# A change to a kernel

A Trainium2 kernel in Tile. Each change is traced through the code before it is run; then its result is given, and at the end why.

## The inputs

From the reference program:

~~~python
D_MODEL = 2048
BATCH = 1
SEQ = 256
DEPTH = 1
MEM_LEN = 256
D_FF = 5632
CONV_CH = 1536
CONV_WIDTH = 31
MLA_HEADS = 12
Q_LORA = 512
KV_LORA = 512
QK_NOPE = 128
QK_ROPE = 64
QK_DIM = QK_NOPE + QK_ROPE
V_HEAD = 128
MEM_HEADS = 4
MEM_HEAD_DIM = 256
N_BRANCH = 3
ROPE_THETA = 10000.0
EPS = 1e-6
Q_BLOCK = 128
IN_SIZES = (2 * CONV_CH, Q_LORA, KV_LORA, QK_ROPE, MEM_HEADS * MEM_HEAD_DIM, N_BRANCH * D_MODEL)
IN_COLS = 2 * CONV_CH + Q_LORA + KV_LORA + QK_ROPE + MEM_HEADS * MEM_HEAD_DIM + N_BRANCH * D_MODEL
kernel_name = "hybrid_gated_conformer_mla_memory_layer"
_first_inputs = setup_inputs
~~~

The reference program's inputs, by name, type and shape:

~~~text
x: float32 [1, 256, 2048]
mem: float32 [1, 256, 2048]
positions: int32 [1, 256]
g_ffn1: float32 [1, 2048]
w_ffn1_gu: float32 [1, 2048, 11264]
w_ffn1_down: float32 [1, 5632, 2048]
g_mix: float32 [1, 2048]
w_in: float32 [1, 2048, 11328]
b_gate: float32 [1, 6144]
conv_w: float32 [1, 31, 1536]
conv_b: float32 [1, 1536]
conv_ln_g: float32 [1, 1536]
conv_ln_b: float32 [1, 1536]
w_conv_out: float32 [1, 1536, 2048]
g_q_a: float32 [1, 512]
w_uq: float32 [1, 512, 2304]
g_kv_a: float32 [1, 512]
w_ukv: float32 [1, 512, 3072]
g_qnorm: float32 [1, 192]
g_knorm: float32 [1, 192]
w_mla_out: float32 [1, 1536, 2048]
g_mem: float32 [1, 2048]
w_mem_kv: float32 [1, 2048, 2048]
g_mqnorm: float32 [1, 256]
g_mknorm: float32 [1, 256]
w_mem_out: float32 [1, 1024, 2048]
w_out: float32 [1, 2048, 2048]
g_ffn2: float32 [1, 2048]
w_ffn2_gu: float32 [1, 2048, 11264]
w_ffn2_down: float32 [1, 5632, 2048]
~~~

## The kernel

This version passes the check below. Parts that the changes do not touch are left out, as marked.

~~~python
import heapq
import math
from contextlib import ExitStack
import numpy as np
import concourse.bass as bass
import concourse.tile as tile
from concourse import mybir
from concourse._compat import with_exitstack
from concourse.masks import make_identity
F32 = mybir.dt.float32
F32R = mybir.dt.float32r
I32 = mybir.dt.int32
AF = mybir.ActivationFunctionType
ALU = mybir.AluOpType
AX = mybir.AxisListType
P = 128
D = 2048
S = 256
D_FF = 5632
CONV_CH = 1536
CONV_W = 31
HEADS = 12
QK_NOPE = 128
QK_ROPE = 64
QK_DIM = 192
MEM_HEADS = 4
MEM_HD = 256
LORA = 512
EPS = 1e-6
ROPE_THETA = 10000.0
CB = 512
NCB = D // CB
PAD = CONV_W - 1
IN_CONV = 0
IN_CQ = 2 * CONV_CH
IN_CKV = IN_CQ + LORA
IN_KPE = IN_CKV + LORA
IN_MQ = IN_KPE + QK_ROPE
IN_GATE = IN_MQ + MEM_HEADS * MEM_HD
MASKED = -1.0e30
MAGIC = float(1.5 * 2.0 ** 23)
NB_GEN = 25
PAIRS = D // (2 * P)
HALF = D_FF // (4 * P)
SEVEN = (0, 2, 4)
N7 = len(SEVEN)
FFN_PLACES = [("raw", 8192)] * 3 + [("h", 8192)] * 3 + [("l", 8192)] * 3 + [("t", 6144), ("th", 6144), ("tl", 6144)]
def split_const(value, widths):
    parts, rest = [], value
    for w in widths:
        e = math.floor(math.log2(abs(rest)))
        q = 2.0 ** (e - w + 1)
        part = math.floor(rest / q) * q
        parts.append(float(part))
        rest -= part
    parts.append(float(np.float32(rest)))
    return parts
def inv_freqs():
    return (ROPE_THETA ** (-np.arange(0, QK_ROPE, 2) / QK_ROPE)).astype(np.float32)
class Layer:
    def __init__(self, ctx, tc, d, out):
        self.tc, self.nc, self.d, self.out = tc, tc.nc, d, out
        pool = lambda **kw: ctx.enter_context(tc.tile_pool(**kw))
# ... lines 64 to 68 left out
        self.mp = pool(name="mp", bufs=4, space=bass.MemoryType.PSUM)
        self.n = 0
        self.slots = self.rings = self.place_of_g = None
# ... lines 72 to 76 left out
    def ffn_stage(self):
        names = [t for t, _ in FFN_PLACES]
        order = {t: [i for i, n in enumerate(names) if n == t] for t in dict.fromkeys(names)}
        if self.rings is not None:
            for t, w in (("raw", "raw"), ("h", "wh"), ("l", "wl")):
                last = {i: -1 for i in order[t]}
                for age, j in enumerate(self.rings[w]):
                    if self.where[j] in last:
                        last[self.where[j]] = age
                order[t].sort(key=last.get)
        self.places([n for _, n in FFN_PLACES])
        self.rings, self.place_of_g = order, None
    def mix_stage(self):
        sizes, at, self.where = [], {}, {}
# ... lines 91 to 106 left out
    def places(self, sizes):
        if self.slots is not None:
            self.slots.close()
        self.slots = ExitStack()
        self.pools = [self.slots.enter_context(self.tc.tile_pool(name=self.nm("p"), bufs=1)) for _ in sizes]
    def at(self, i, shape, dt, name):
        return self.pools[i].tile([P] + list(shape), dt, tag="p", name=self.nm(name))
    def slot(self, tag, shape, dt, name=None):
        ring = self.rings[tag]
        i = ring.pop(0)
        ring.append(i)
        return self.at(i, shape, dt, name or tag)
    def gen2(self, at, shape, dt=F32, name="g"):
        return self.at(self.place_of_g[at], shape, dt, name)
    def nm(self, s):
        self.n += 1
        return f"{s}_{self.n}"
    def gen(self, shape, dt=F32, name="g"):
        return self.gp.tile([P] + list(shape), dt, tag="gen", name=self.nm(name))
    def const(self, shape, dt=F32, name="c"):
        n = self.nm(name)
        return self.cst.tile(shape, dt, tag=n, name=n)
    def small(self, shape, name="st"):
        return self.sp.tile([P] + list(shape), F32, tag="small", bufs=24, name=self.nm(name))
    def acc(self):
        return self.accp.tile([P, CB], F32, tag="acc", name=self.nm("acc"))
    def misc(self):
        return self.mp.tile([P, CB], F32, tag="misc", name=self.nm("misc"))
    def junk(self):
        return self.sp.tile([P, CB], F32, tag="junk", bufs=2, name=self.nm("junk"))
    def defer(self, chunks, fn):
        self.n += 1
        heapq.heappush(self.due, (self.clock + chunks, self.n, fn))
    def tick(self, chunks):
        self.clock += chunks
        while self.due and self.due[0][0] <= self.clock:
            heapq.heappop(self.due)[2]()
    def until(self, ready):
        while not ready():
            heapq.heappop(self.due)[2]()
    def flush(self):
        self.until(lambda: not self.due)
    def pinned(self, ins, pin=False):
        return self.tc.keep_in_program_order(ins) if pin or self.pin else ins
    def chunk(self, W, k0, kk, c0, N):
        nc = self.nc
        raw = self.slot("raw", [kk, N], F32)
        nc.sync.dma_start(out=raw, in_=W[k0 * P:(k0 + kk) * P, c0:c0 + N].rearrange("(k p) c -> p k c", p=P))
        wh = self.slot("wh", [kk, N], F32R)
        self.pinned(nc.scalar.copy(wh, raw))
        wl = self.slot("wl", [kk, N], F32R)
        self.pinned(nc.vector.tensor_tensor(out=wl, in0=raw, in1=wh.bitcast(F32), op=ALU.subtract))
        return wh, wl
    def linear(self, W, c0, N, xT, nk, ahead=()):
        nc = self.nc
        ps = [self.acc()[:, :N] for _ in range(2)]
        step = max(2, 1024 // N)
        ahead = list(ahead)
        for k0 in range(0, nk, step):
            kk = min(step, nk - k0)
            wh, wl = ahead.pop(0) if ahead else self.chunk(W, k0, kk, c0, N)
            for j in range(kk):
                kt = k0 + j
                xh, xl = xT(kt)
                st, sp = kt == 0, kt == nk - 1
                for tt in range(2):
                    t = slice(tt * P, tt * P + P)
                    nc.tensor.matmul(ps[tt], xh[:, t], wh[:, j, :], start=st, stop=False)
                    nc.tensor.matmul(ps[tt], xl[:, t], wh[:, j, :], start=False, stop=False)
                    nc.tensor.matmul(ps[tt], xh[:, t], wl[:, j, :], start=False, stop=sp)
            self.tick(kk * N / 1024.0)
        return ps
    def rsqrt_mean(self, ss, n, dim, out=None):
        gp = self.nc.gpsimd
        v = self.small([n], "v")
        gp.tensor_scalar(out=v, in0=ss, scalar1=1.0 / dim, scalar2=EPS, op0=ALU.mult, op1=ALU.add)
        r = self.small([n], "r") if out is None else out
        gp.tensor_tensor(out=r, in0=v, in1=self.mhalf[:, :n], op=ALU.pow)
        return r
    def sumsq(self, acc_ap, src, scale=1.0, pin=False):
        j = self.junk()
        shp = src.shape
        n = 1
        for s in shp[1:]:
            n *= s
        self.pinned(self.nc.scalar.activation(out=j[:, :n], in_=src, func=AF.Square, scale=scale,
                                              accum_out=acc_ap), pin)
    def split_from(self, h, l, src, scale=None):
        nc = self.nc
        if scale is None:
            self.pinned(nc.scalar.copy(h, src))
            self.pinned(nc.vector.tensor_tensor(out=l, in0=src, in1=h.bitcast(F32), op=ALU.subtract))
        else:
            self.pinned(nc.scalar.activation(out=h, in_=src, func=AF.Identity, scale=scale))
            self.pinned(nc.vector.scalar_tensor_tensor(out=l, in0=src, scalar=scale, in1=h.bitcast(F32),
                                                       op0=ALU.mult, op1=ALU.subtract))
    def block_T(self, src, gain, delay=0.0, step=0.0):
        nc = self.nc
        t = {"left": 2}
        def piece(j0):
            if j0 == 0:
                t["h"] = self.gen([4, S], F32R, "tH")
                t["l"] = self.gen([4, S], F32R, "tL")
            h, l = t["h"], t["l"]
            ps = self.misc().rearrange("p (j t) -> p j t", j=2)
            for j in range(2):
                for tt in range(2):
                    nc.tensor.transpose(ps[:, j, tt * P:(tt + 1) * P],
                                        src[:, tt, (j0 + j) * P:(j0 + j + 1) * P], self.ident)
            g0 = gain(j0)
            if g0 is None or isinstance(g0, float):
                self.split_from(h[:, j0:j0 + 2, :], l[:, j0:j0 + 2, :], ps, g0)
            else:
                for j in range(2):
                    self.split_from(h[:, j0 + j, :], l[:, j0 + j, :], ps[:, j, :], gain(j0 + j))
            t["left"] -= 1
        for i in range(2):
            if delay + i * step > 0:
                self.defer(delay + i * step, lambda i=i: piece(2 * i))
            else:
                piece(2 * i)
        return t
    def xT_fn(self, blocks):
        def get(kt):
            t = blocks[kt // 4]
            self.until(lambda: t["left"] < 2 - kt % 4 // 2)
            return t["h"][:, kt % 4, :], t["l"][:, kt % 4, :]
        return get
    def stats(self, xs, dim, delay, step=1.0, pin=False, t=None):
        t = {} if t is None else t
        ss = self.small([2, len(xs)], "ss")
        def one(c):
            for tt in range(2):
                self.sumsq(ss[:, tt, c:c + 1], xs[c][:, tt], pin=pin)
        def last():
            t["r"] = self.finish_stats(ss, dim)
        for c in range(len(xs)):
            self.defer(delay + step * c, lambda c=c: one(c))
        self.defer(delay + step * len(xs), last)
        return t
    def get(self, t, key="r"):
        self.until(lambda: key in t)
        return t[key]
    def setup(self):
        nc, d = self.nc, self.d
        self.ident = self.const([P, P], name="ident")
        make_identity(nc, self.ident)
        self.mhalf = self.const([P, 16], name="mhalf")
        nc.gpsimd.memset(self.mhalf, -0.5)
    def load_gains(self, rows, name, eng):
        st, total, spans = self.load_rows(rows, eng)
        return self.turn_rows(st, total, spans, name)
    def load_rows(self, rows, eng):
        total = sum(r.shape[0] // P for r in rows)
        st = self.gen([CB], F32, "rows")
        o, spans = 0, []
        for r in rows:
            n = r.shape[0] // P
            eng.dma_start(out=st[o:o + n, :P], in_=r.rearrange("(n p) -> n p", p=P))
            spans.append((o, n))
            o += n
        return st, total, spans
    def turn_rows(self, st, total, spans, name):
        nc = self.nc
        ps = self.misc()
        self.pinned(nc.tensor.transpose(ps[:, :total], st[:total, :P], self.ident[:total, :total]), name == "gains")
        cols = self.const([P, total], name=name)
        nc.scalar.copy(cols, ps[:, :total])
        return [cols[:, a:a + n] for a, n in spans]
    def load_mixer(self):
        nc, d = self.nc, self.d
        self.rows = self.load_rows(
            [d["g_mix"], d["g_ffn2"], d["conv_ln_g"], d["conv_ln_b"], d["conv_b"], d["g_q_a"],
             d["g_kv_a"], d["g_qnorm"][0:P], d["g_knorm"][0:P], d["g_mqnorm"], d["g_mknorm"]], nc.gpsimd)
        self.taps = []
        for b in range(3):
            st = self.gen([CB], F32, "taps")
            nc.gpsimd.dma_start(out=st[:CONV_W, :], in_=d["conv_w"][:, b * CB:(b + 1) * CB])
            self.taps.append(st)
    def setup_mixer(self):
        nc, d = self.nc, self.d
        (self.g_mix, self.g_ffn2, self.ln_g, self.ln_b, self.cv_b, self.g_q_a, self.g_kv_a,
         gqn, gkn, gmq, gmk) = self.turn_rows(*self.rows, "gains")
        self.g_nope = self.const([P, 1], name="g_nope")
        nc.vector.tensor_tensor(out=self.g_nope, in0=gqn, in1=gkn, op=ALU.mult)
# ... lines 292 to 302 left out
        self.mask = self.const([P, S], name="mask")
        nc.gpsimd.memset(self.mask, 0.0)
        nc.gpsimd.affine_select(out=self.mask, in_=self.mask, compare_op=ALU.is_ge, fill=MASKED, base=P,
                                pattern=[[-1, S]], channel_multiplier=1)
        self.ones = self.const([P, P], name="ones")
        nc.gpsimd.memset(self.ones, 1.0)
        self.eps = self.const([P, 1], name="eps")
        nc.gpsimd.memset(self.eps, EPS)
        self.rope_tables()
    def rope_tables(self):
# ... lines 313 to 316 left out
        for i, f in enumerate(inv_freqs()):
            nc.gpsimd.memset(invf[:, i:i + 1], float(f))
        pi_ = self.const([P, 2], I32, name="posi")
        nc.gpsimd.dma_start(out=pi_, in_=d["positions"].rearrange("(t p) -> p t", p=P),
                            )
        pf = self.const([P, 2], name="posf")
        self.pinned(v.tensor_copy(pf, pi_), True)
        W = self.gen([16, 2, H2], F32, "rope")
# ... lines 325 to 328 left out
        TWO_PI = 2.0 * math.pi
        BIG = 4096.0 * TWO_PI
        def nearest(out, src, per):
            v.tensor_scalar(out=fl(out), in0=fl(src), scalar1=1.0 / per, scalar2=MAGIC, op0=ALU.mult, op1=ALU.add)
            v.tensor_scalar(out=fl(out), in0=fl(out), scalar1=MAGIC, scalar2=None, op0=ALU.subtract)
        def sub(acc, n, c):
            v.scalar_tensor_tensor(out=fl(acc), in0=fl(n), scalar=-c, in1=fl(acc), op0=ALU.mult, op1=ALU.add)
# ... lines 336 to 352 left out
        LIM = 3.1415925
# ... lines 354 to 360 left out
        for nmq in ("g_qnorm", "g_knorm"):
            g = self.const([P, QK_ROPE], name="gr")
            nc.gpsimd.dma_start(out=g, in_=d[nmq][P:QK_DIM].partition_broadcast(P))
            C = self.const([P, 2, QK_ROPE], name="ropeC")
            Sn = self.const([P, 2, QK_ROPE], name="ropeS")
            for half in range(2):
                hs_ = slice(half * H2, (half + 1) * H2)
                ho_ = slice((1 - half) * H2, (2 - half) * H2)
                v.tensor_tensor(out=C[:, :, hs_], in0=cs, in1=g[:, hs_].unsqueeze(1).to_broadcast([P, 2, H2]),
                                op=ALU.mult)
# ... lines 371 to 374 left out
    def pair_chunk(self, W3, pr, cs, seven, step=4):
        nc = self.nc
        ka = slice(2 * pr * P, (2 * pr + 1) * P)
        kb = slice((2 * pr + 1) * P, (2 * pr + 2) * P)
        raw = self.slot("raw", [4, CB], F32)
        def split(src, tags, n, step):
            h = self.slot(tags[0], [n, CB], F32R)
            l = self.slot(tags[1], [n, CB], F32R)
            for o in range(0, n, step):
                r = slice(o, o + step)
                self.pinned(nc.scalar.copy(h[:, r], src[:, r]))
                self.pinned(nc.vector.tensor_tensor(out=l[:, r], in0=src[:, r], in1=h[:, r].bitcast(F32),
                                                    op=ALU.subtract))
            return [(h[:, i], l[:, i]) for i in range(n)]
        if not seven:
            for i, k in enumerate((ka, kb)):
                if step == 1:
                    for g in range(2):
                        self.pinned(nc.sync.dma_start(out=raw[:, 2 * i + g], in_=W3[k, g, cs]), self.pin_dma)
                else:
                    self.pinned(nc.sync.dma_start(out=raw[:, 2 * i:2 * i + 2], in_=W3[k, :, cs]), self.pin_dma)
            return split(raw, "hl", 4, step)
        nc.sync.dma_start(out=raw[:, 0:2], in_=W3[ka, :, cs])
        nc.sync.dma_start(out=raw[:, 2], in_=W3[kb, 1, cs])
        nc.sync.dma_start(out=raw[:, 3], in_=W3[kb, 0, cs])
        t = self.slot("t", [3, CB], F32)
        add = lambda o, x, y: nc.vector.tensor_tensor(out=o, in0=x, in1=y, op=ALU.add)
        add(t[:, 0:2], raw[:, 0:2], raw[:, 1:3])
        add(raw[:, 1], t[:, 0], raw[:, 2])
        add(t[:, 2], raw[:, 1], raw[:, 3])
        b11, t2, b22, b21 = split(raw, "hl", 4, 4)
        t1, t3, t4 = split(t, ("th", "tl"), 3, 3)
        return b11, t2, t1, t3, b21, t4, b22
    def mul(self, ps, x, w, st, sp):
        nc = self.nc
        (xh, xl), (wh, wl) = x, w
        nc.tensor.matmul(ps, xh, wh, start=st, stop=False)
        nc.tensor.matmul(ps, xl, wh, start=False, stop=False)
        nc.tensor.matmul(ps, xh, wl, start=False, stop=sp)
    def seven_forms(self, x, e):
        v = self.nc.vector
        v.tensor_tensor(out=e[:, 0:2], in0=x[:, 1:3], in1=x[:, 0:2], op=ALU.subtract)
        v.tensor_tensor(out=e[:, 2], in0=e[:, 1], in1=x[:, 0], op=ALU.add)
        v.tensor_tensor(out=x[:, 1], in0=x[:, 3], in1=e[:, 2], op=ALU.subtract)
        h = self.gen([7, P], F32R, "xsH")
        l = self.gen([7, P], F32R, "xsL")
        self.split_from(h[:, 0:4], l[:, 0:4], x)
        self.split_from(h[:, 4:7], l[:, 4:7], e)
        f = [(h[:, i], l[:, i]) for i in range(7)]
        return dict(a11=f[0], s3=f[1], a22=f[2], a12=f[3], s7=f[4], s5=f[5], s6=f[6])
    def eight_forms(self, x):
        hl = self.gen([2, 4, P], F32R, "xN")
        self.split_from(hl[:, 0], hl[:, 1], x)
        f = [(hl[:, 0, i], hl[:, 1, i]) for i in range(4)]
        return [[f[0], f[1]], [f[3], f[2]]]
    def pair_forms(self, xn, pr, g, seven):
        nc = self.nc
        ps = self.misc().rearrange("p (j t) -> p j t", j=4)
        o = 2 * (pr % 2)
        for j, (k, tt) in enumerate(((0, 0), (0, 1), (1, 1), (1, 0))):
            nc.tensor.transpose(ps[:, j], xn[:, tt, (o + k) * P:(o + k + 1) * P], self.ident)
        x = self.gen([7, P], F32, "xf")
        for k in range(2):
            nc.scalar.activation(out=x[:, 2 * k:2 * k + 2], in_=ps[:, 2 * k:2 * k + 2], func=AF.Identity,
                                 scale=g[:, 2 * pr + k:2 * pr + k + 1])
        return self.seven_forms(x[:, 0:4], x[:, 4:7]) if seven else self.eight_forms(x[:, 0:4])
    def quad(self, n8, n7, rest=None):
        return dict(F=[self.acc() for _ in range(4)], Q=None, E=None, begun=set(),
                    left=[n8 + n7] * 3 + [n8], done7=0, rest=rest)
    def put(self, q, i, x, w, last):
        self.mul(q["F"][i], x, w, i not in q["begun"], last)
        q["begun"].add(i)
    def eight(self, q, w, f, last=False):
        left = q["left"]
        for i in range(4):
            left[i] -= 1
        todo = [(2 * g + tt, k, g, tt) for k in range(2) for g in range(2) for tt in range(2)]
        for i, k, g, tt in sorted(todo) if last else todo:
            self.put(q, i, f[k][tt], w[2 * k + g], k == 1 and left[i] == 0)
    def seven(self, q, w, f):
        b11, t2, t1, t3, b21, t4, b22 = w
        if q["Q"] is None:
            q["Q"] = [self.misc() for _ in range(4)]
        st = q["done7"] == 0
        q["done7"] += 1
        for i, x, y in ((2, "s5", t1), (3, "s7", t3), (0, "a11", b11), (1, "s6", t2)):
            self.mul(q["Q"][i], f[x], y, st, q["done7"] == N7)
        for i, x, y in ((1, "a22", t4), (0, "a12", b21), (2, "s3", b22)):
            q["left"][i] -= 1
            self.put(q, i, f[x], y, q["left"][i] == 0)
        if q["done7"] == N7:
            self.remainders(q)
            q["done7"], q["Q"] = 0, None
            if q["rest"] is not None:
                q["rest"](q["E"])
    def remainders(self, q):
        nc, v = self.nc, self.nc.vector
        p1, q6, p5, p7 = q["Q"]
        q["E"] = e = [self.gen([2, CB], F32, "E") for _ in range(2)]
        nc.scalar.copy(e[0][:, 0], p1)
        v.tensor_tensor(out=e[0][:, 1], in0=q6, in1=e[0][:, 0], op=ALU.subtract)
        v.tensor_tensor(out=e[1][:, 0], in0=e[0][:, 1], in1=p5, op=ALU.subtract)
        v.scalar_tensor_tensor(out=e[0][:, 1], in0=e[0][:, 1], scalar=-1.0, in1=p7, op0=ALU.mult, op1=ALU.subtract)
        v.tensor_tensor(out=e[1][:, 1], in0=e[1][:, 0], in1=p7, op=ALU.add)
    def run_pairs(self, units, end=None):
        def chunk(n):
            _, pr, seven, _, W3, cs, _, _ = units[n]
            self.begun += 1
            return self.pair_chunk(W3, pr, cs, seven, 1 if self.begun == 1 else 2 if self.begun < 7 else 4)
        w = chunk(0)
        for n, (q, pr, seven, forms, W3, cs, last, after) in enumerate(units):
            q, f = q(), forms(pr)
            if n + 1 < len(units):
                nxt = chunk(n + 1)
            elif end is not None:
                end()
            if seven:
                self.seven(q, w, f)
            else:
                self.eight(q, w, f, last)
            w = nxt
            self.tick(4.0)
            after(q)
    def plain_run(self, W3, cs, blocks, after):
        get = self.xT_fn(blocks)
        def forms(pr):
            r = []
            for k in range(2):
                h, l = get(2 * pr + k)
                r.append([(h[:, tt * P:tt * P + P], l[:, tt * P:tt * P + P]) for tt in range(2)])
            return r
        q = self.lazy(lambda: self.quad(PAIRS, 0))
        return [(q, pr, False, forms, W3, cs, pr == PAIRS - 1, lambda q, pr=pr: after(pr, q)) for pr in range(PAIRS)]
    def mixed_run(self, W3, cs, forms, after):
        q = self.lazy(lambda: self.quad(PAIRS - N7, N7))
        return [(q, pr, pr in SEVEN, forms.__getitem__, W3, cs, pr == PAIRS - 1,
                 lambda q, pr=pr: after(pr, q)) for pr in range(PAIRS)]
    def prepare(self, forms, xs, c, gain, rstd_):
        rstd = self.get(rstd_)
        for tt in range(2):
            self.nc.scalar.activation(out=xs[c][:, tt], in_=xs[c][:, tt], func=AF.Identity, scale=rstd[:, tt:tt + 1])
        for pr in (2 * c, 2 * c + 1):
            forms[pr] = self.pair_forms(xs[c], pr, gain, pr in SEVEN)
    def lazy(self, make):
        got = []
        def get():
            if not got:
                got.append(make())
            return got[0]
        return get
    def ffn(self, W, forms, W_down, load, done, blocks=None, xs=None, gain=None, rstd_=None, between=None):
# ... lines 526 to 528 left out
        def turn(h):
            t = self.gen([2, 4, P], F32, "hT")
            hT.append(t)
            for pr in range(2):
                ps = self.misc().rearrange("p (j t) -> p j t", j=4)
                for j, (k, tt) in enumerate(((0, 0), (0, 1), (1, 1), (1, 0))):
                    nc.tensor.transpose(ps[:, j], h[:, tt, (2 * pr + k) * P:(2 * pr + k + 1) * P], self.ident)
                nc.scalar.copy(t[:, pr], ps)
        NB = D_FF // CB
        def after(b, pos, q):
            if b == 0 and blocks is not None and PAIRS - 5 <= pos < PAIRS - 1:
                self.prepare(forms, xs, pos - (PAIRS - 5), gain, rstd_)
            if b == NB - 1:
                forms.pop(pos)
                hidden(pos - (PAIRS - 2))
            if pos < PAIRS - 1:
                return
            F, E = q["F"], q["E"]
            if E is None:
                rstd = self.get(rstd_)
            if between is not None and b < 2:
                between[b]()
            sg = self.gen([2, CB], F32, "sg")
            h = self.gen([2, CB], F32, "h")
            for tt in range(2):
                if E is None:
                    nc.scalar.activation(out=sg[:, tt], in_=F[tt], func=AF.Silu, scale=rstd[:, tt:tt + 1])
                else:
                    nc.vector.tensor_tensor(out=sg[:, tt], in0=F[tt], in1=E[0][:, tt], op=ALU.add)
                    nc.scalar.activation(out=sg[:, tt], in_=sg[:, tt], func=AF.Silu)
            for tt in range(2):
                if E is None:
                    nc.vector.scalar_tensor_tensor(out=h[:, tt], in0=F[2 + tt], scalar=rstd[:, tt:tt + 1],
                                                   in1=sg[:, tt], op0=ALU.mult, op1=ALU.mult)
                else:
                    nc.vector.tensor_tensor(out=h[:, tt], in0=F[2 + tt], in1=E[1][:, tt], op=ALU.add)
            if E is not None:
                nc.vector.tensor_tensor(out=h, in0=h, in1=sg, op=ALU.mult)
            self.defer(4.0 * 6 - 1, lambda: turn(h))
        units = []
        for b in range(NB):
            cs = slice(b * CB, (b + 1) * CB)
            then = lambda pos, q, b=b: after(b, pos, q)
            if b == 0 and blocks is not None:
                units += self.plain_run(W3, cs, blocks, then)
            else:
                units += self.mixed_run(W3, cs, forms, then)
        hid = {}
        ys = {}
        def hidden(m):
            half, p = divmod(m, HALF)
            if half not in (0, 2) or m < 0:
                return
            pr = half // 2 * HALF + p
            self.until(lambda: pr // 2 < len(hT))
            x = hT[pr // 2][:, pr % 2]
            hid[pr] = (self.seven_forms(x, self.gen([3, P], F32, "xf")) if p in SEVEN else self.eight_forms(x))
        def rest(g):
            def add(E):
                for c in (0, 1):
                    nc.vector.scalar_tensor_tensor(out=ys[2 * g + c], in0=E[c], scalar=0.5, in1=ys[2 * g + c],
                                                   op0=ALU.mult, op1=ALU.add)
            return add
        runs = ((1, 0), (0, 0), (0, 1), (1, 1))
        q0 = self.lazy(lambda: self.quad(2 * (HALF - N7), 2 * N7, rest(0)))
        q1 = [self.lazy(lambda: self.quad(HALF - N7, N7, rest(1))) for _ in range(2)]
        for r, (g, half) in enumerate(runs):
            V = W_down[:, g * 2 * CB:(g + 1) * 2 * CB].rearrange("k (g f) -> k g f", g=2)
            q = q0 if g == 0 else q1[half]
            units += [(q, half * HALF + p, p in SEVEN, hid.__getitem__, V, slice(0, CB), p == HALF - 1 and r != 1,
                       lambda q, m=r * HALF + p: down(m, q)) for p in range(HALF)]
        def down(m, q):
            r, p = divmod(m, HALF)
            g, half = runs[r]
            if r in (1, 3):
                hid.pop(half * HALF + p)
            hidden(m + 2)
            if r < 2 and p == 0:
                for c in (2 * g, 2 * g + 1):
                    ys[c] = load(c)
            if p < HALF - 1 or r == 1:
                return
            for c in range(2):
                y = ys[2 * g + c]
                for tt in range(2):
                    nc.vector.scalar_tensor_tensor(out=y[:, tt], in0=q["F"][2 * c + tt], scalar=0.5, in1=y[:, tt],
                                                   op0=ALU.mult, op1=ALU.add)
                if r > 1:
                    done(2 * g + c, y)
        return units
    def finish_stats(self, ss, dim):
        s2 = self.small([2], "s2")
        self.nc.vector.tensor_reduce(out=s2, in_=ss, axis=AX.X, op=ALU.add)
        return self.rsqrt_mean(s2, 2, dim)
    def gains(self, name, c):
        g = getattr(self, name)
        return lambda j: g[:, 4 * c + j:4 * c + j + 1]
    def run(self):
# ... lines 627 to 631 left out
        mem_v = d["mem"].rearrange("(t p) c -> p t c", p=P)
        ms, memT, xs, forms = [], [], [], {}
        rmem, rstd = {}, {}
        self.kvd = [self.dp.tile([P, 2, CB], F32, tag=f"kv{c}", name=f"kv{c}") for c in range(NCB)]
        self.ssk = self.const([P, 2, 2, 2], name="ssmk")
        def load_in(to, v, c):
            x = self.gen([2, CB], F32, "x")
            n = CB // 2 if to is ms and c == 0 else CB
            for o in range(0, CB, n):
                self.pinned(nc.sync.dma_start(out=x[:, :, o:o + n], in_=v[:, :, c * CB + o:c * CB + o + n]), True)
            to.append(x)
        def turn_m(c):
            memT.append(self.block_T(ms[c], lambda j: self.g_mem[:, 4 * c + j:4 * c + j + 1], 0.0, 0.1))
        def mem_unit(g, pos, q):
            n = PAIRS * g + pos
            self.pin = False
            self.pin_dma = n < 4
# ... lines 649 to 652 left out
            if n == 2:
                self.stats(ms, D, 0.1, 2.0, True, rmem)
            if 3 <= n < 3 + NCB:
                load_in(xs, x_v, n - 3)
            if n == 6:
                self.stats(xs, D, 0.1, 2.0, True, rstd)
            if n in (9, 11, 13, 14):
                self.prepare(forms, xs, {9: 0, 11: 1, 13: 2, 14: 3}[n], self.g_ffn1, rstd)
            if pos < PAIRS - 1:
                return
            r = self.get(rmem)
            kv = []
            for c in range(2):
                t = self.gen([2, CB], F32, "mkv")
                kv.append(t)
                for tt in range(2):
                    nc.scalar.activation(out=t[:, tt], in_=q["F"][2 * c + tt], func=AF.Identity,
                                         scale=r[:, tt:tt + 1])
                nc.gpsimd.dma_start(out=self.kvd[2 * g + c], in_=t)
            if g == 0:
                for h in range(MEM_HEADS):
                    self.defer(4.0 + 4 * h, lambda h=h: self.head_sumsq(self.ssk, kv, h))
        self.g_ffn1, self.g_mem = self.load_gains([d["g_ffn1"], d["g_mem"]], "g1", nc.scalar)
        load_in(ms, mem_v, 0)
        turn_m(0)
        W3 = d["w_mem_kv"].rearrange("k (h g f) -> k h g f", h=2, g=2)
        units = []
        for g in range(2):
            units += self.plain_run(W3[:, g], slice(0, CB), memT, lambda pos, q, g=g: mem_unit(g, pos, q))
        xd = [self.dp.tile([P, 2, CB], F32, tag=f"xd{c}", name=f"xd{c}") for c in range(NCB)]
        xd2 = [self.dp.tile([P, 2, CB], F32, tag=f"xe{c}", name=f"xe{c}") for c in range(NCB)]
        xm, bm = [None] * NCB, [None] * NCB
        ahead = []
        def residual(v):
            def load(c):
                x = self.gen([2, CB], F32, "x")
                nc.gpsimd.dma_start(out=x, in_=v(c))
                return x
            return load
        def done1(c, x):
            nc.gpsimd.dma_start(out=xd[c], in_=x)
            xm[c] = x
            bm[c] = self.block_T(x, self.gains("g_mix", c), *((24.0, 2.0) if c < 2 else (1.0, 1.0)))
        def end1():
            self.mix_stage()
            ahead.extend(self.chunk(d["w_in"], k0, 2, CONV_CH, CB) for k0 in (0, 2))
        units += self.ffn(d["w_ffn1_gu"], forms, d["w_ffn1_down"], residual(lambda c: x_v[:, :, c * CB:(c + 1) * CB]),
                          done1, between=(self.load_mixer, self.setup_mixer))
        self.run_pairs(units, end1)
        rstd = self.stats(xm, D, 2.5, 1.0)
        merged = self.mixer(self.xT_fn(bm), rstd, ahead)
        mT = merged
        xs, blocks = [], []
        for c in range(NCB):
            x = self.gen([2, CB], F32, "x1")
            nc.gpsimd.dma_start(out=x, in_=xd[c])
            xs.append(x)
        for c in range(NCB):
            ps = self.linear(d["w_out"], c * CB, CB, self.xT_fn(mT), D // P)
            for tt in range(2):
                nc.vector.tensor_tensor(out=xs[c][:, tt], in0=ps[tt], in1=xs[c][:, tt], op=ALU.add)
            blocks.append(self.block_T(xs[c], self.gains("g_ffn2", c), 1.0, 1.0))
        rstd = self.stats(xs, D, 2.5, 1.0)
        self.ffn_stage()
        for c in range(NCB):
            nc.gpsimd.dma_start(out=xd2[c], in_=xs[c])
        def done2(c, x):
            for tt in range(2):
                nc.scalar.dma_start(out=out_v[:, tt, c * CB:(c + 1) * CB], in_=x[:, tt])
        self.run_pairs(self.ffn(d["w_ffn2_gu"], {}, d["w_ffn2_down"], residual(lambda c: xd2[c]), done2,
                                blocks, xs, self.g_ffn2, rstd))
        self.slots.close()
    def mixer(self, xT, rstd_, ahead):
        nc, d = self.nc, self.d
        W = d["w_in"]
        KT = D // P
        aT = [self.gen2(i, [3, PAD + S], F32, "aT") for i in range(4)]
        ys = [self.gen2(4 + i, [4, S], F32, "y") for i in range(3)]
        for a in aT:
            nc.gpsimd.memset(a[:, :, 0:PAD], 0.0)
        for b in range(3):
            p2 = self.linear(W, CONV_CH + b * CB, CB, xT, KT, ahead if b == 0 else ())
            if b == 0:
                r0 = self.get(rstd_)
                self.rmix = rstd = self.const([P, 2], name="rmix")
                nc.vector.tensor_copy(rstd, r0)
            sg = self.gen([2, CB], F32, "csg")
            for tt in range(2):
                nc.scalar.activation(out=sg[:, tt], in_=p2[tt], func=AF.Sigmoid, scale=rstd[:, tt:tt + 1])
            p1 = self.linear(W, b * CB, CB, xT, KT)
            a = self.gen([2, CB], F32, "ca")
            for tt in range(2):
                nc.vector.scalar_tensor_tensor(out=a[:, tt], in0=p1[tt], scalar=rstd[:, tt:tt + 1], in1=sg[:, tt],
                                               op0=ALU.mult, op1=ALU.mult)
            def piece(j0, a, b):
                ps = self.misc().rearrange("p (j t) -> p j t", j=2)
                for j in range(2):
                    for tt in range(2):
                        nc.tensor.transpose(ps[:, j, tt * P:(tt + 1) * P],
                                            a[:, tt, (j0 + j) * P:(j0 + j + 1) * P], self.ident)
                for j in range(2):
                    ch = 4 * b + j0 + j
                    dst = aT[ch // 3][:, ch % 3, :]
                    nc.scalar.copy(dst[:, PAD:], ps[:, j])
                    nc.scalar.activation(out=ys[ch // 4][:, ch % 4], in_=dst[:, 0:S], func=AF.Identity,
                                         scale=self.cw[:, ch, 0:1], bias=self.cv_b[:, ch:ch + 1])
            for i in range(2):
                self.defer(2.0 + 1.5 * i, lambda i=i, a=a, b=b: piece(2 * i, a, b))
        cqT = self.latent(W, IN_CQ, xT, KT, self.g_q_a)
        ckvT = self.latent(W, IN_CKV, xT, KT, self.g_kv_a)
        mq = [self.gen([2, CB], F32, "mq") for _ in range(2)]
        ssq = self.const([P, 2, 2, 2], name="ssmq")
        kpe = self.const([P, 2, QK_ROPE], name="kpe")
        sskp = self.const([P, 2, 1], name="sskp")
        def q_head(h, src):
            i, hh = h // 2, h % 2
            sl = slice(hh * MEM_HD, (hh + 1) * MEM_HD)
            for tt in range(2):
                nc.scalar.activation(out=mq[i][:, tt, sl], in_=src[tt], func=AF.Identity, scale=rstd[:, tt:tt + 1])
            self.defer(1.0 + 1.5 * h, lambda: self.head_sumsq(ssq, mq, h))
        ps = self.linear(W, IN_KPE, QK_ROPE + MEM_HD, xT, KT)
        for tt in range(2):
            nc.vector.tensor_scalar(out=kpe[:, tt], in0=ps[tt][:, 0:QK_ROPE], scalar1=rstd[:, tt:tt + 1],
                                    scalar2=None, op0=ALU.mult)
            self.sumsq(sskp[:, tt], kpe[:, tt])
        q_head(0, [p[:, QK_ROPE:] for p in ps])
        ps = self.linear(W, IN_MQ + MEM_HD, 2 * MEM_HD, xT, KT)
        q_head(1, [p[:, 0:MEM_HD] for p in ps])
        q_head(2, [p[:, MEM_HD:] for p in ps])
        ps = self.linear(W, IN_MQ + 3 * MEM_HD, MEM_HD, xT, KT)
        q_head(3, ps)
        C, Sn = self.rope["g_knorm"]
# ... lines 785 to 787 left out
        nc.vector.tensor_tensor(out=t[:, :, 0:H2], in0=kpe[:, :, H2:], in1=Sn[:, :, 0:H2], op=ALU.mult)
        nc.vector.tensor_tensor(out=t[:, :, H2:], in0=kpe[:, :, 0:H2], in1=Sn[:, :, H2:], op=ALU.mult)
        nc.vector.tensor_tensor(out=krot, in0=kpe, in1=C, op=ALU.mult)
        nc.vector.tensor_tensor(out=krot, in0=krot, in1=t, op=ALU.add)
        kv = []
        for c in range(NCB):
            t = self.gen([2, CB], F32, "mkv")
            nc.gpsimd.dma_start(out=t, in_=self.kvd[c])
            kv.append(t)
        self.flush()
        omT = self.mem_attention(mq, kv[:2], kv[2:], ssq, self.ssk)
        oT = [{"h": self.gen([4, S], F32R, "oH"), "l": self.gen([4, S], F32R, "oL"), "left": 0} for _ in range(3)]
        merged = [None] * NCB
        gates = {}
        def gate(i, c):
            gates[i, c] = self.gate_block(W, xT, i, c)
        def y_c(c):
            ps = self.linear(d["w_mem_out"], c * CB, CB, self.xT_fn(omT), 8)
            m = merged[c] = self.gen([2, CB], F32, "merged")
            g = gates.pop((2, c))
            for tt in range(2):
                nc.vector.scalar_tensor_tensor(out=m[:, tt], in0=g[:, tt], scalar=1.0, in1=ps[tt],
                                               op0=ALU.add, op1=ALU.mult)
        for c in range(NCB):
            gate(2, c)
        self.flush()
        fill = [[lambda: y_c(0), lambda: y_c(1)], [lambda: y_c(2), lambda: y_c(3)]]
        fill += [[lambda c=c: gate(1, c)] for c in range(NCB)]
        for pr in range(HEADS // 2):
            self.mla_pair(pr, cqT, ckvT, krot, sskp, oT)
            for f in fill[pr]:
                f()
        yT = self.conv(aT, ys)
        def add(c, ps, g):
            for tt in range(2):
                t = self.sp.tile([P, CB], F32, tag="junk", bufs=2, name=self.nm("madd"))
                nc.vector.scalar_tensor_tensor(out=t, in0=g[:, tt], scalar=1.0, in1=ps[tt],
                                               op0=ALU.add, op1=ALU.mult)
                nc.vector.tensor_tensor(out=merged[c][:, tt], in0=t, in1=merged[c][:, tt], op=ALU.add)
        for c in range(NCB):
            gate(0, c)
        self.flush()
        for c in range(NCB):
            ps = self.linear(d["w_conv_out"], c * CB, CB, self.xT_fn(yT), 12)
            add(c, ps, gates.pop((0, c)))
        mT = []
        for c in range(NCB):
            ps = self.linear(d["w_mla_out"], c * CB, CB, self.xT_fn(oT), 12)
            add(c, ps, gates.pop((1, c)))
            mT.append(self.block_T(merged[c], lambda j: 0.5, 1.0, 1.0))
        return mT
    def gate_block(self, W, xT, i, c):
        nc = self.nc
        off = i * D + c * CB
        ps = self.linear(W, IN_GATE + off, CB, xT, D // P)
        bias = self.slot("bg", [CB], F32)
        nc.gpsimd.dma_start(out=bias, in_=self.d["b_gate"][off:off + CB].partition_broadcast(P))
        g = self.gen([2, CB], F32, "gate")
        for tt in range(2):
            nc.vector.scalar_tensor_tensor(out=g[:, tt], in0=ps[tt], scalar=self.rmix[:, tt:tt + 1], in1=bias,
                                           op0=ALU.mult, op1=ALU.add)
            nc.scalar.activation(out=g[:, tt], in_=g[:, tt], func=AF.Tanh, scale=0.5)
        return g
    def latent(self, W, c0, xT, KT, gain):
        nc = self.nc
        ps = self.linear(W, c0, CB, xT, KT)
        c = self.gen([2, CB], F32, "lat")
        for tt in range(2):
            nc.scalar.activation(out=c[:, tt], in_=ps[tt], func=AF.Identity, scale=self.rmix[:, tt:tt + 1])
        t = self.block_T(c, lambda j: gain[:, j:j + 1], 1.0, 1.0)
        rr = self.const([P, 2], name="rlat")
        def norm():
            ss = self.small([2], "ssl")
            for tt in range(2):
                self.sumsq(ss[:, tt:tt + 1], c[:, tt])
            self.rsqrt_mean(ss, 2, LORA, rr)
        self.defer(3.0, norm)
        return t, rr
    def conv(self, aT, ys):
        nc = self.nc
        for k in range(1, CONV_W):
            for ch in range(12):
                y = ys[ch // 4][:, ch % 4]
                nc.vector.scalar_tensor_tensor(out=y, in0=aT[ch // 3][:, ch % 3, k:k + S],
                                               scalar=self.cw[:, ch, k:k + 1], in1=y, op0=ALU.mult, op1=ALU.add)
        def channel_mean(tiles):
            t = self.gen([4, S], F32, "lns")
            nc.vector.tensor_tensor(out=t, in0=tiles[0], in1=tiles[1], op=ALU.add)
            nc.vector.tensor_tensor(out=t, in0=t, in1=tiles[2], op=ALU.add)
            nc.vector.tensor_tensor(out=t[:, 0:2], in0=t[:, 0:2], in1=t[:, 2:4], op=ALU.add)
            nc.vector.tensor_tensor(out=t[:, 0], in0=t[:, 0], in1=t[:, 1], op=ALU.add)
            ps = self.misc()
            nc.tensor.matmul(ps[:, :S], self.ones, t[:, 0], start=True, stop=True)
            return ps[:, :S]
        m = self.gen2(0, [4, S], F32, "lnm")
        yT = []
        def centre():
            nc.scalar.activation(out=m[:, 0], in_=channel_mean(ys), func=AF.Identity, scale=1.0 / CONV_CH)
            for y in ys:
                nc.vector.tensor_tensor(out=y, in0=y, in1=m[:, 0:1].to_broadcast([P, 4, S]), op=ALU.subtract)
            self.sq = [self.gen2(1 + i, [4, S], F32, "lnq") for i in range(3)]
            for y, q in zip(ys, self.sq):
                nc.scalar.activation(out=q, in_=y, func=AF.Square)
        def scale():
            nc.scalar.activation(out=m[:, 1], in_=channel_mean(self.sq), func=AF.Sqrt, scale=1.0 / CONV_CH,
                                 bias=self.eps)
            nc.vector.reciprocal(m[:, 2], m[:, 1])
        def third(b):
            y = ys[b]
            nc.vector.tensor_tensor(out=y, in0=y, in1=m[:, 2:3].to_broadcast([P, 4, S]), op=ALU.mult)
            for j in range(4):
                ch = 4 * b + j
                nc.scalar.activation(out=y[:, j], in_=y[:, j], func=AF.Silu, scale=self.ln_g[:, ch:ch + 1],
                                     bias=self.ln_b[:, ch:ch + 1])
            h = self.gen2(1 + 2 * b, [4, S], F32R, "yH")
            l = self.gen2(2 + 2 * b, [4, S], F32R, "yL") if b < 2 else self.gen([4, S], F32R, "yL")
            self.split_from(h, l, y)
            yT.append({"h": h, "l": l, "left": 0})
        self.defer(8.0, centre)
        self.defer(14.0, scale)
# ... lines 908 to 910 left out
    def head_sumsq(self, ss, tiles, h):
        i, hh = h // 2, h % 2
        for tt in range(2):
            self.sumsq(ss[:, i, tt, hh:hh + 1], tiles[i][:, tt, hh * MEM_HD:(hh + 1) * MEM_HD])
    def mem_attention(self, mq, mk, mv, ssq, ssk):
# ... lines 916 to 919 left out
        scale = MEM_HD ** -0.5
        fl = lambda a: a.rearrange("p a b c -> p (a b c)")
        self.rsqrt_mean(fl(ssk), 8, MEM_HD, fl(rk))
        rq = self.rsqrt_mean(fl(ssq), 8, MEM_HD)
        nc.gpsimd.tensor_scalar(out=fl(sq), in0=rq, scalar1=scale, scalar2=None, op0=ALU.mult)
        nc.gpsimd.tensor_scalar(out=fl(nsq), in0=rq, scalar1=-scale, scalar2=None, op0=ALU.mult)
        omT = [{"h": self.gen([4, S], F32R, "omH"), "l": self.gen([4, S], F32R, "omL"), "left": 0}
               for _ in range(2)]
        def keys(h):
            i, hh = h // 2, h % 2
            hd = slice(hh * MEM_HD, (hh + 1) * MEM_HD)
            for tt in range(2):
                nc.vector.tensor_scalar(out=mk[i][:, tt, hd], in0=mk[i][:, tt, hd], scalar1=rk[:, i, tt, hh:hh + 1],
                                        scalar2=None, op0=ALU.mult)
        def turn(h, t):
            i, hh = h // 2, h % 2
            qk = t["qk"] = self.gen([2, 2, S], F32, "mqk")
            for w, src in ((0, mq[i]), (1, mk[i])):
# ... lines 938 to 942 left out
                if w == 0:
                    for dc in range(2):
                        nc.scalar.activation(out=qk[:, 0, dc], in_=ps[:, dc], func=AF.Identity,
                                             scale=self.g_mm[:, dc:dc + 1])
                else:
                    nc.vector.tensor_copy(qk[:, 1], ps)
        def scores(h, t):
# ... lines 950 to 970 left out
        def probs(h, t):
            e = t["e"]
            ps = self.misc().rearrange("p (j t) -> p j t", j=2)
            for kt in range(2):
                for tt in range(2):
                    nc.tensor.transpose(ps[:, kt, tt * P:(tt + 1) * P], e[:, 0, tt, kt * P:(kt + 1) * P], self.ident)
            nc.scalar.copy(e[:, 1], ps)
        def values(h, t):
            i, hh = h // 2, h % 2
            e = t["e"]
            o = self.misc().rearrange("p (j t) -> p j t", j=2)
            for dv in range(2):
                c = hh * MEM_HD + dv * P
                for kt in range(2):
                    nc.tensor.matmul(o[:, dv], mv[i][:, kt, c:c + P], e[:, 1, kt], start=kt == 0, stop=kt == 1)
            self.split_from(omT[i]["h"][:, 2 * hh:2 * hh + 2], omT[i]["l"][:, 2 * hh:2 * hh + 2], o)
# ... lines 987 to 992 left out
    def mla_pair(self, pr, cqT, ckvT, krot, sskp, oT):
# ... lines 994 to 997 left out
        H2 = QK_ROPE // 2
        pq = self.linear(d["w_uq"], pr * 2 * QK_DIM, 2 * QK_DIM, self.xT_fn([cq]), 4)
        qk = self.gen([2, 2, 2, P], F32, "qk")
        rv = self.gen([2, 2, 2, P], F32, "rv")
        ssq = self.small([2, 2], "ssq")
        C, Sn = self.rope["g_qnorm"]
        for tt in range(2):
# ... lines 1005 to 1009 left out
            tmp = self.sp.tile([P, 2, QK_ROPE], F32, tag="rt", bufs=2, name=self.nm("rt"))
# ... lines 1011 to 1017 left out
        nsq = self.small([2, 2], "nsq")
        gp = nc.gpsimd
        for tt in range(2):
            gp.tensor_scalar(out=sq[:, tt], in0=rq[:, tt], scalar1=rcq[:, tt:tt + 1], scalar2=QK_DIM ** -0.5,
                             op0=ALU.mult, op1=ALU.mult)
        fl = lambda a: a.rearrange("p a b -> p (a b)")
        gp.tensor_scalar(out=fl(nsq), in0=fl(sq), scalar1=-1.0, scalar2=None, op0=ALU.mult)
        pk = self.linear(d["w_ukv"], pr * CB, CB, self.xT_fn([ck]), 4)
        k4 = [pk[tt].rearrange("p (h w d) -> p h w d", h=2, w=2) for tt in range(2)]
        ssk = self.small([2, 2], "ssk")
        for tt in range(2):
            for h in range(2):
                self.sumsq(ssk[:, tt, h:h + 1], k4[tt][:, h, 0], scale=rck[:, tt:tt + 1])
        for tt in range(2):
# ... lines 1032 to 1034 left out
        for tt in range(2):
            gp.tensor_scalar(out=rkn[:, tt], in0=rk[:, tt], scalar1=rck[:, tt:tt + 1], scalar2=None, op0=ALU.mult)
        for tt in range(2):
# ... lines 1038 to 1043 left out
        T = {}
        def turn():
            qkT = T["qk"] = self.gen([2, 2, S], F32, "qkT")
            roT = T["ro"] = self.slot("bg", [2, S], F32, "roT")
            for w in range(2):
# ... lines 1049 to 1052 left out
                if w == 0:
                    nc.scalar.activation(out=qkT[:, 0], in_=ps, func=AF.Identity, scale=self.g_nope)
                else:
                    v.tensor_copy(qkT[:, 1], ps)
            ps = self.misc().rearrange("p (w t) -> p w t", w=2)
# ... lines 1058 to 1062 left out
        def scores(h):
            qkT, roT = T["qk"], T["ro"]
            hr = slice(h * QK_ROPE, (h + 1) * QK_ROPE)
            sc = self.misc()
            for tt, (o, n, _) in enumerate(parts):
                t = slice(tt * P, tt * P + P)
                nc.tensor.matmul(sc[:, o:o + n], qkT[:, 0, h, t], qkT[:, 1, h, 0:n], start=True, stop=False)
                nc.tensor.matmul(sc[:, o:o + n], roT[hr, 0, t], roT[hr, 1, 0:n], start=False, stop=True)
# ... lines 1071 to 1086 left out
        def probs(h):
            e = T["e", h]
            ps = self.misc()
            for j in range(3):
                nc.tensor.transpose(ps[:, j * P:(j + 1) * P], e[:, j * P:(j + 1) * P], self.ident)
            nc.scalar.copy(e[:, 2 * S:2 * S + 3 * P], ps[:, 0:3 * P])
        def values(h):
            e, head = T["e", h], 2 * pr + h
            o = self.misc()[:, :S]
            nc.tensor.matmul(o, rv[:, 0, 1, h], e[:, 2 * S:3 * S], start=True, stop=False)
            nc.tensor.matmul(o[:, P:], rv[:, 1, 1, h], e[:, 3 * S:3 * S + P], start=False, stop=True)
            t = oT[head // 4]
            self.split_from(t["h"][:, head % 4], t["l"][:, head % 4], o)
# ... lines 1100 to 1105 left out
def tile_hybrid_layer(ctx: ExitStack, tc: tile.TileContext, *aps):
    d = {n: a for n, a in zip(_INS, aps)}
    Layer(ctx, tc, {n: a[0] for n, a in d.items()}, aps[len(_INS)][0]).run()
_INS = ["x", "mem", "positions", "g_ffn1", "w_ffn1_gu", "w_ffn1_down", "g_mix", "w_in", "b_gate", "conv_w",
# ... lines 1110 to 1112 left out
_OUTS = [((1, S, D), "float32")]
def kernel(**inputs):
# ... lines 1115 to 1118 left out
    for name in _INS:
        a = np.ascontiguousarray(inputs[name])
        arrays[f"in_{name}_dram"] = a
        args.append(nc.dram_tensor(f"in_{name}_dram", a.shape, mybir.dt.from_np(a.dtype), kind="ExternalInput").ap())
    for i, (shape, dtype) in enumerate(_OUTS):
        dt = mybir.dt.from_np(np.dtype(dtype))
        args.append(nc.dram_tensor(f"out_{i}_dram", shape, dt, kind="ExternalOutput").ap())
# ... lines 1126 to 1130 left out
~~~

## The check

Each version is built for the chip and then run in the instruction-level simulator with its race detector on. The run must end, and the outputs must be finite and agree with the reference within bounds. A version can fail by a data race, a semaphore race, a deadlock, NaN or inf, wrong values, a read of memory that it has not written, or a refusal by the build. The simulator fills memory that was never written with NaN and refuses most reads of bytes that still belong to an earlier tile. Tile gives a tile its slot at its first write; tiles of one tag take their slots in the order in which the code first writes them, while other ready work may be reordered; a deadlock over slots is found when the kernel is built.

## Change 1, to the kernel above

~~~diff
--- before.py
+++ after.py
@@ -436,7 +436,7 @@
         x = self.gen([7, P], F32, "xf")
         for k in range(2):
             nc.scalar.activation(out=x[:, 2 * k:2 * k + 2], in_=ps[:, 2 * k:2 * k + 2], func=AF.Identity,
-                                 scale=g[:, 2 * pr + k:2 * pr + k + 1])
+                                 scale=0.5 if g is None else g[:, 2 * pr + k:2 * pr + k + 1])
         return self.seven_forms(x[:, 0:4], x[:, 4:7]) if seven else self.eight_forms(x[:, 0:4])
     def quad(self, n8, n7, rest=None):
         return dict(F=[self.acc() for _ in range(4)], Q=None, E=None, begun=set(),
@@ -701,26 +701,53 @@
         self.run_pairs(units, end1)
         rstd = self.stats(xm, D, 2.5, 1.0)
         merged = self.mixer(self.xT_fn(bm), rstd, ahead)
-        mT = merged
         xs, blocks = [], []
         for c in range(NCB):
             x = self.gen([2, CB], F32, "x1")
             nc.gpsimd.dma_start(out=x, in_=xd[c])
             xs.append(x)
-        for c in range(NCB):
-            ps = self.linear(d["w_out"], c * CB, CB, self.xT_fn(mT), D // P)
-            for tt in range(2):
-                nc.vector.tensor_tensor(out=xs[c][:, tt], in0=ps[tt], in1=xs[c][:, tt], op=ALU.add)
-            blocks.append(self.block_T(xs[c], self.gains("g_ffn2", c), 1.0, 1.0))
-        rstd = self.stats(xs, D, 2.5, 1.0)
+        rstd = {}
+        forms = {}
+        def form(pr):
+            if pr not in forms:
+                forms[pr] = self.pair_forms(merged[pr // 2], pr, None, pr in SEVEN)
+            return forms[pr]
+        def joined(g, pr, q):
+            if g == 0 and pr == orders[0][0]:
+                for p in range(PAIRS):
+                    form(p)
+            if g == 1:
+                forms.pop(pr)
+            if pr == SEVEN[-1]:
+                for c in range(2):
+                    x = xs[2 * g + c]
+                    nc.vector.tensor_tensor(out=x, in0=q["E"][c], in1=x, op=ALU.add)
+            if pr < PAIRS - 1:
+                return
+            for c in (2 * g, 2 * g + 1):
+                x = xs[c]
+                for tt in range(2):
+                    nc.vector.tensor_tensor(out=x[:, tt], in0=q["F"][2 * (c % 2) + tt], in1=x[:, tt], op=ALU.add)
+                nc.gpsimd.dma_start(out=xd2[c], in_=x)
+                blocks.append(self.block_T(x, self.gains("g_ffn2", c), *((24.0, 2.0) if g == 0 else (1.0, 1.0))))
+            if g == 1:
+                self.stats(xs, D, 2.5, 1.0, t=rstd)
+        orders = ((1, 3, 0, 5, 2, 6, 4, 7), range(PAIRS))
+        for pr in range(PAIRS - 2):
+            form(pr)
         self.ffn_stage()
-        for c in range(NCB):
-            nc.gpsimd.dma_start(out=xd2[c], in_=xs[c])
+        units = []
+        for g in range(2):
+            V = d["w_out"][:, g * 2 * CB:(g + 1) * 2 * CB].rearrange("k (g f) -> k g f", g=2)
+            q = self.lazy(lambda: self.quad(PAIRS - N7, N7))
+            units += [(q, pr, pr in SEVEN, form, V, slice(0, CB), pr == PAIRS - 1,
+                       lambda q, pr=pr, g=g: joined(g, pr, q)) for pr in orders[g]]
         def done2(c, x):
             for tt in range(2):
                 nc.scalar.dma_start(out=out_v[:, tt, c * CB:(c + 1) * CB], in_=x[:, tt])
-        self.run_pairs(self.ffn(d["w_ffn2_gu"], {}, d["w_ffn2_down"], residual(lambda c: xd2[c]), done2,
-                                blocks, xs, self.g_ffn2, rstd))
+        units += self.ffn(d["w_ffn2_gu"], {}, d["w_ffn2_down"], residual(lambda c: xd2[c]), done2,
+                          blocks, xs, self.g_ffn2, rstd)
+        self.run_pairs(units)
         self.slots.close()
     def mixer(self, xT, rstd_, ahead):
         nc, d = self.nc, self.d
@@ -830,12 +857,10 @@
         for c in range(NCB):
             ps = self.linear(d["w_conv_out"], c * CB, CB, self.xT_fn(yT), 12)
             add(c, ps, gates.pop((0, c)))
-        mT = []
         for c in range(NCB):
             ps = self.linear(d["w_mla_out"], c * CB, CB, self.xT_fn(oT), 12)
             add(c, ps, gates.pop((1, c)))
-            mT.append(self.block_T(merged[c], lambda j: 0.5, 1.0, 1.0))
-        return mT
+        return merged
     def gate_block(self, W, xT, i, c):
         nc = self.nc
         off = i * D + c * CB
~~~

### Trace

1. Hunks in order.
- `pair_forms`: the scale operand is 0.5 when `g is None`, else the gain column.
- `run`: `mT` and the `linear` over `w_out` go. Two quads (g=0, 1) of eight pair units take their place. They touch tag `gen` (forms, E), tag `misc` (transposes, Q), tag `acc` (F), the FFN places, `xs`, `xd2`, `blocks` and `rstd`.
- `ffn_stage()` moves ahead of `w_out`. The FFN2 units join the same `run_pairs`.
- `mixer`: the `block_T` calls on `merged` go, and `merged` is returned raw.

2. Is the new scale operand legal? `scale=0.5` on a ScalarE `Identity` is an immediate, and the Trainium skill's ScalarE page lets scale be an immediate or a per-partition pointer. The old path applied the same 0.5 through `block_T(merged[c], lambda j: 0.5, ...)`. It is applied once now, and `joined` adds F and E without a further factor. Consistent.

3. Is `pair_forms` indexed correctly on `merged`? Tile `merged[c]` is [P,2,CB], and pair pr reads `merged[pr // 2]` at `o = 2 * (pr % 2)`. For pr=0 that is columns 0..255 of tile 0; for pr=5, columns 256..511 of tile 2, global 1280..1535; for pr=7, 1792..2047. `pair_chunk` reads rows `2*pr*P` onward, 1280..1535 for pr=5. The contraction indices match.

4. Weight view: `V` is `w_out[:, g*1024:(g+1)*1024]` split into two blocks of 512, with `cs = slice(0, CB)`. `W3[ka, :, cs]` is [128,2,512], the shape of `raw[:, 0:2]`. This is the same form as the V of `w_ffn1_down`.

5. Does the odd order (1,3,0,5,2,6,4,7) break the accumulation flags?
- `left` starts as [8,8,8,5].
- First trip pr=1, eight: all four F tiles get start through `begun`; left is [7,7,7,4].
- pr=3 gives [6,6,6,3]. pr=0, seven, decrements indices 1, 0, 2 only: [5,5,5,3].
- pr=5: [4,4,4,2]. pr=2: [3,3,3,2]. pr=6: [2,2,2,1]. pr=4: [1,1,1,1].
- pr=7, last, reaches zero everywhere, and stop falls on k==1.
Each F tile is started once in its own bank. For g=1 the natural order also ends on pr=7 with zeros.

6. Is E ready where it is read? `done7` reaches 3 at the third seven, which is pr=4 in both orders, since 0 and 2 precede it. `remainders` then sets `q["E"]`, and `joined` runs after `seven`, testing `pr == SEVEN[-1]`, i.e. 4. E[c] is [P,2,CB], added once to `xs[2*g+c]`. The F part adds `q["F"][2*(c%2)+tt]`: for c=2, F[0] and F[1]; for c=3, F[2] and F[3]. FFN1 pairs `F[2+tt]` with `E[1][:, tt]`, so the pairing is the same.

7. Q holds all four `misc` buffers from the first seven to `remainders`. Does any transpose ask for a fifth in that span?
- g=0: Q is live from position 2 (pr=0) to position 6 (pr=4). Pairs 0..5 are formed before `run_pairs`. Pairs 6 and 7 are formed in `joined` when `pr == orders[0][0]`, after position 0. Both precede Q.
- Deferred work: `self.flush()` ran before the `w_conv_out` loop, and the printed loops after it defer nothing, as `block_T` on `merged` is gone. The queue is empty through g=0.
- g=1: `joined(0, 7)` at clock T defers pieces at T+24 and T+26. Ticks after positions 0..5 give T+4 up to T+24. The first pieces fire in the tick of position 5, after Q was released at position 4; the T+26 ones fire at position 6.
- FFN2: the g=1 blocks fire at U+1 and U+2, in the first tick of the plain run, which has no sevens. `turn` keeps its 23-chunk delay, so it fires at position 5 of a later run.
No fifth request falls inside a hold.

8. Do `gen` tiles outrun their slots? `NB_GEN = 25`; its use in `__init__` is left out. After all eight pairs are formed, three sevens hold two tiles each and five eights one each: 11. With `xs` 4, `merged` 4 and one `xf` the peak is 20. `merged` then dies. E adds 2: 4+11+2 = 17. In g=1 each pair's forms are popped after use; four tiles for blocks 0 and 1 arrive at position 5, with only pairs 5..7 left (3 tiles). FFN2 block 0 starts with xs 4 + blocks 8 = 12. Its prepared forms climb to 11 while blocks 0 and 1 die after pair 3, so the peak is about 4+4+11+1 = 20. It fits.

9. `acc`: `quad` takes four. The g=1 F tiles are written only after `joined(0,7)` has emitted the reads of the g=0 F tiles, and `lazy` delays `acc()` to first use. FFN2's quad follows `joined(1,7)` likewise. No cycle: those reads need only E, `xs` and matmuls issued earlier.

10. Closing the mixer's places early: `ffn_stage()` now comes after the first six forms. Pairs 6 and 7 read `merged` and write `gen` and `misc`, none of which lives in a place. The `xs` tiles are `gen`. The conv results in places were last read by the `w_conv_out` matmuls. The weight splits of `w_out` use rings raw, h, l, t, th, tl, all in `FFN_PLACES`.

11. Late-filled containers: `ffn(...)` receives an empty `blocks` and an empty `rstd`. The printed tests are `blocks is not None`, and `xT_fn` indexes `blocks[kt // 4]` only when forms are asked for, after `joined(1,7)`. c is appended as 0,1 then 2,3, matching the indices. Lines 526 to 528 of `ffn` are left out. `stats(..., t=rstd)` fills the same dict by U+6.5, i.e. by the second tick; the first `get` is in `prepare` at pos 3. No unfilled read.

12. `prepare` scales `xs[c]` in place at pos 3..6. The transposes for `block_T`, the squares and the DMA `out=xd2[c], in_=x` are all emitted earlier on the final sum, and Tile orders the overwrite behind them. `residual` reads `xd2[c]` in the down stage, long after its write. The DRAM tile dependency is tracked as for `xd`.

13. Closures: `lambda q, pr=pr, g=g` binds both. The tuple stores each g's own `q` object. `mem_unit` also captures `xs`, `forms` and `rstd`, but it ran inside the first `run_pairs`, before the rebinding. `forms.pop(pr)` happens only for g=1, once per pair, and nothing recreates a popped form.

14. Precision: `w_out` now has three of eight pairs through the seven-product form, with fp32 sums and high/low splits as in both FFNs. The error should stay of the same order. The check's bound is not given as a number, so a small doubt remains.

15. Weighing: no fault found. The riskiest new access is the set of transposes for pairs 6 and 7 and the g=0 `block_T` against the four held `misc` banks. It is closed by `if g == 0 and pr == orders[0][0]` and by the delay `(24.0, 2.0)`. The forecast is a pass, with residual risk in slot pressure under unseen lines.

Verdict before the run: it passes the check (chance of passing: 88 in 100).

### Result

The version passed the check.

## Why change 1 passed

A near version deadlocked:

~~~text
DeadlockException: Deadlock detected!
Tile raw_2540_13344 (needed by I-13345, InstDMACopy from kernel.py::395) is waiting for a slot of tag 'p' of pool 'p_2463' (bufs=1); all of that tag's slots are held by raw_2517_13203.
Tile raw_2543_13375 (needed by I-13376, InstDMACopy from kernel.py::397) is waiting for a slot of tag 'p' of pool 'p_2462' (bufs=1); all of that tag's slots are held by raw_2526_13254.
Tile h_2527_13257 (needed by I-13259, InstTensorCopy from kernel.py::385) is waiting for a slot of tag 'p' of pool 'p_2465' (bufs=1); all of that tag's slots are held by h_2503_13115.
[cut]
~~~

From that version to this one:

~~~diff
--- before.py
+++ after.py
@@ -713,14 +713,15 @@
                 forms[pr] = self.pair_forms(merged[pr // 2], pr, None, pr in SEVEN)
             return forms[pr]
-        def joined(g, pos, q):
-            if g == 0 and pos + 2 < PAIRS:
-                form(pos + 2)
+        def joined(g, pr, q):
+            if g == 0 and pr == orders[0][0]:
+                for p in range(PAIRS):
+                    form(p)
             if g == 1:
-                forms.pop(pos)
-            if q["E"] is not None and pos == SEVEN[-1]:
+                forms.pop(pr)
+            if pr == SEVEN[-1]:
                 for c in range(2):
                     x = xs[2 * g + c]
                     nc.vector.tensor_tensor(out=x, in0=q["E"][c], in1=x, op=ALU.add)
-            if pos < PAIRS - 1:
+            if pr < PAIRS - 1:
                 return
             for c in (2 * g, 2 * g + 1):
@@ -732,4 +733,7 @@
             if g == 1:
                 self.stats(xs, D, 2.5, 1.0, t=rstd)
+        orders = ((1, 3, 0, 5, 2, 6, 4, 7), range(PAIRS))
+        for pr in range(PAIRS - 2):
+            form(pr)
         self.ffn_stage()
         units = []
@@ -738,5 +742,5 @@
             q = self.lazy(lambda: self.quad(PAIRS - N7, N7))
             units += [(q, pr, pr in SEVEN, form, V, slice(0, CB), pr == PAIRS - 1,
-                       lambda q, pr=pr, g=g: joined(g, pr, q)) for pr in range(PAIRS)]
+                       lambda q, pr=pr, g=g: joined(g, pr, q)) for pr in orders[g]]
         def done2(c, x):
             for tt in range(2):
~~~

The tightest place is `mp`, with `bufs=4`. `seven` takes all four `misc` buffers as `q["Q"]` at the first seven pair and frees them only through `remainders`, after the third. Any `pair_forms` in that span needs a fifth `self.misc()`.

In the passing version, `for pr in range(PAIRS - 2): form(pr)` makes pairs 0 to 5 first. `joined` makes 6 and 7 after the first unit, pr=1, which is an eight. With `orders[0]`, Q is held from position 2 to position 6, so every transpose precedes it. The delay `(24.0, 2.0)` puts the g=0 blocks at positions 5 and 6 of g=1, after Q is freed at position 4.

The near version ran `range(PAIRS)`, so pr=0 took Q first. Then `form(pos + 2)` asked for a fifth buffer for pair 2. That buffer could come only from `remainders`, which needs the seven products of pairs 2 and 4, and so those very forms. The printed message names only `raw` and `h` tiles waiting for weight places held by `raw_2517_13203`, `raw_2526_13254` and `h_2503_13115`. That is likely the backlog behind the stalled matmuls; the `misc` pair is not in the uncut part. The rule comes from the code's counts and the checker's stated slot order.

On a chip. No chip run of this version is shown, and a pass in the simulator leaves that open.

The trace in hindsight. The forecast was right. Step 7 decided it: it counted the four held `misc` buffers and placed every transpose outside the span.
Step 8 is false in two counts. "the peak is 20" keeps all of `merged`; at form 7 only `merged[3]` is live, so 4+1+11+1 = 17. "4+4+11+1 = 20" keeps block 2 and all of `xs`; at the last `prepare` `xs[3]`, block 3's two tiles, 11 forms and one `xf` are live: 15. Both stay under 25.
The pass settles step 14's doubt about the bound for these inputs, and slot pressure. Steps 8, 9 and 11 leaned on left-out lines of `__init__` and `ffn`.

To carry over. When products that hold every buffer of a PSUM tag across several units are added to a loop, list each other request for that tag between first take and release, and check that the release waits for none of them, be it by data or by the order in which tiles of one tag take their slots.
